# A change to a kernel

A Trainium2 kernel in Tile. Each change is traced through the code before it is run; then its result is given, and at the end why.

## The inputs

From the reference program:

~~~python
D_MODEL = 1024
BATCH = 1
SEQ = 2048
DEPTH = 1
HEAD_DIM = 64
N_Q_HEADS = 8
N_KV_HEADS = 2
GQA_GROUP = N_Q_HEADS // N_KV_HEADS
D_ATTN = N_Q_HEADS * HEAD_DIM
D_KV = N_KV_HEADS * HEAD_DIM
N_CONV_GROUPS = 8
D_CONV = D_MODEL - D_ATTN
D_MIX = D_ATTN + D_CONV
D_IN = D_ATTN + 2 * D_KV + 3 * D_CONV
WINDOW = 128
BLOCK = 128
CONV_WIDTH = 3
D_FF = 2816
ROPE_THETA = 10000.0
EPS = 1e-6
N_MOD = 6
kernel_name = "hybrid_swa_shortconv_convffn_adaln"
_drawn_inputs = setup_inputs
def setup_inputs(seed: int = 0) -> dict:
    key = jax.random.key(seed)
    ks = jax.random.split(key, 20)
    f32 = jnp.float32
    nrm = lambda k, shape, scale: (jax.random.normal(k, shape, f32) * scale)
    gain = lambda k, shape: 1.0 + 0.05 * jax.random.normal(k, shape, f32)
    L = DEPTH
    return {
        "x": jax.random.normal(ks[0], (BATCH, SEQ, D_MODEL), f32),
        "c": jax.random.normal(ks[1], (BATCH, D_MODEL), f32),
        "positions": jnp.arange(SEQ, dtype=jnp.int32)[None, :]
                     + jax.random.randint(ks[2], (BATCH, 1), 0, 4096, dtype=jnp.int32),
        "ada_w": nrm(ks[3], (L, D_MODEL, N_MOD * D_MODEL), 0.5 * D_MODEL ** -0.5),
        "ada_b": nrm(ks[4], (L, N_MOD * D_MODEL), 0.02),
        "norm1_g": gain(ks[5], (L, D_MODEL)),
        "w_in": nrm(ks[6], (L, D_MODEL, D_IN), D_MODEL ** -0.5),
        "b_in": nrm(ks[7], (L, D_IN), 0.02),
        "conv_w": nrm(ks[8], (L, CONV_WIDTH, D_CONV), CONV_WIDTH ** -0.5),
        "attn_sinks": nrm(ks[9], (L, N_Q_HEADS), 0.5),
        "out_norm_attn_g": gain(ks[10], (L, D_ATTN)),
        "out_norm_conv_g": gain(ks[11], (L, D_CONV)),
        "w_o": nrm(ks[12], (L, D_MIX, D_MODEL), D_MIX ** -0.5),
        "norm2_g": gain(ks[13], (L, D_MODEL)),
        "w_up": nrm(ks[14], (L, D_MODEL, 2 * D_FF), D_MODEL ** -0.5),
        "ffn_conv_w": nrm(ks[15], (L, CONV_WIDTH, D_FF), CONV_WIDTH ** -0.5),
        "ffn_conv_b": nrm(ks[16], (L, D_FF), 0.02),
        "w_down": nrm(ks[17], (L, D_FF, D_MODEL), D_FF ** -0.5),
        "final_norm_g": gain(ks[18], (D_MODEL,)),
    }
def setup_inputs(seed=0):
    import zlib
    import numpy as np
    out = dict(_drawn_inputs(seed))
    spreads = {}
    factors = {'b_in': 4.135,
     'attn_sinks': 8.0,
     'out_norm_attn_g': 5.268,
     'out_norm_conv_g': 5.306,
     'norm2_g': 3.662,
     'ffn_conv_b': 8.0}
    for name, (base, spread) in spreads.items():
        noise = np.random.default_rng([zlib.crc32(name.encode()), seed]).standard_normal(out[name].shape)
        drawn = base * np.exp(spread * noise) if base else spread * noise
        out[name] = __import__('jax').numpy.asarray(drawn.astype(out[name].dtype))
    for name, factor in factors.items():
        out[name] = (out[name] * factor).astype(out[name].dtype)
    return out
~~~

## The kernel

This version passes the check below.

~~~python
import contextlib
import concourse.bass as bass
import concourse.tile as tile
from concourse import mybir
from concourse.masks import make_identity
F32 = mybir.dt.float32
F32R = mybir.dt.float32r
I32 = mybir.dt.int32
AF = mybir.ActivationFunctionType
ALU = mybir.AluOpType
PSUM = bass.MemoryType.PSUM
DRAM = bass.MemoryType.DRAM
D = 1024
S = 2048
FF = 2816
NFF = FF // 128
T = 512
NQ = S // T
NB = T // 128
EPS = 1e-6
MAGIC = 12582912.0
INV2PI = 0.15915494309189535
PI_F = 3.1415925
TWO_PI = (6.28125, 0.00193023681640625, 5.066394805908203e-06, 3.968374517882012e-09)
INV_FREQ = [
    '0x1.0000000000000p+0', '0x1.7ff2220000000p-1', '0x1.1feb340000000p-1', '0x1.afd1360000000p-2',
    '0x1.43d1360000000p-2', '0x1.e5a8480000000p-3', '0x1.6c310e0000000p-3', '0x1.111aee0000000p-3',
    '0x1.99999a0000000p-4', '0x1.33281c0000000p-4', '0x1.ccab860000000p-5', '0x1.59742a0000000p-5',
    '0x1.030dc40000000p-5', '0x1.8486a00000000p-6', '0x1.235a720000000p-6', '0x1.b4f7e20000000p-7',
    '0x1.47ae140000000p-7', '0x1.eb73600000000p-8', '0x1.7089380000000p-8', '0x1.145cee0000000p-8',
    '0x1.9e7c6e0000000p-9', '0x1.36d21a0000000p-9', '0x1.d22a500000000p-10', '0x1.5d931c0000000p-10',
    '0x1.0624de0000000p-10', '0x1.8929180000000p-11', '0x1.26d42c0000000p-11', '0x1.ba2e4c0000000p-12',
    '0x1.4b96be0000000p-12', '0x1.f150280000000p-13', '0x1.74eea60000000p-13', '0x1.17a8e40000000p-13',
]
PACK = [('b_in', 18), ('g1n', 8), ('g2n', 8), ('gf', 8), ('ga', 4), ('gc', 4), ('cw', 12),
        ('fw', 3 * NFF), ('fb', NFF), ('ada_b', 48), ('sink', 8), ('freq', 1)]
OFF = {}
_o = 0
for _n, _w in PACK:
    OFF[_n] = _o
    _o += _w
NP = _o
def body(tc, xT, pos, pk_d, c_d, ada_d, w_in, w_o, w_up, w_dn, outT):
    nc = tc.nc
    with tc.tile_pool(name="cst", bufs=1) as cst, \
         tc.tile_pool(name="sb", bufs=1) as sb, \
         tc.tile_pool(name="ps", bufs=1, space=PSUM) as pp, \
         tc.tile_pool(name="dr", bufs=1, space=DRAM) as dr:
        build(nc, tc, cst, sb, pp, dr, xT, pos, pk_d, c_d, ada_d, w_in, w_o, w_up, w_dn, outT)
def build(nc, tc, cst, sb, pp, dr, xT, pos, pk_d, c_d, ada_d, w_in, w_o, w_up, w_dn, outT):
    act = nc.scalar.activation
    vec = nc.vector
    pool = nc.gpsimd
    dma = nc.sync.dma_start
    static = [True]
    def mm(*a, **k):
        i = nc.tensor.matmul(*a, **k)
        if static[0]:
            tc.keep_in_program_order(i)
    def transpose(*a):
        i = nc.tensor.transpose(*a)
        if static[0]:
            tc.keep_in_program_order(i)
    PBUFS = {'ps': 2, 'sc': 2, 'tr': 2, 'pv': 1}
    def ps_tile(tag='ps'):
        return pp.tile([128, 512], F32, tag=tag, name=tag, bufs=PBUFS[tag])
    def aux_tile():
        return pp.tile([128, 512], F32, tag="aux", name="aux", bufs=1)
    TAGS = {'h': (1024, 8), 'y': (1024, 8), 'qs': (1024, 4), 'pp': (1024, 2), 'pt': (512, 6),
            'wr': (1024, 3), 'wh': (1024, 2), 'wl': (1024, 2), 'xa': (512, 3), 'sq': (512, 2), 'st': (512, 2),
            'rq': (512, 4), 'cv': (512, 2), 'cz': (514, 2), 'xr': (512, 2),
            'ya': (2048, 1), 'yc': (2048, 1), 'kt': (2560, 1), 'vt': (1280, 1)}
    def t(tag, shape=None, dt=F32):
        n, bufs = TAGS[tag]
        return sb.tile(shape or [128, n], dt, tag=tag, name=tag, bufs=bufs)
    pk = cst.tile([128, NP], F32, name="pk")
    nc.scalar.dma_start(pk, pk_d)
    def col(name, i, n=1):
        return pk[:, OFF[name] + i:OFF[name] + i + n]
    ident = cst.tile([128, 128], F32, name="ident")
    make_identity(nc, ident)
    ones = cst.tile([128, 128], F32, name="ones")
    vec.memset(ones, 1.0)
    sel = [t('pt', [128, 4, 128]) for _ in range(2)]
    for c in range(2):
        for i in range(4):
            s_ = sel[c][:, :, 32 * i:32 * i + 32]
            src = ident.rearrange("p (b f) -> p b f", b=4)
            if c == 1 and i % 2 == 0:
                pool.tensor_scalar(out=s_, in0=src, scalar1=-1.0, scalar2=None, op0=ALU.mult)
            else:
                pool.tensor_copy(s_, src)
    mask = cst.tile([128, 256], F32, name="mask")
    vec.memset(mask, 0.0)
    pool.affine_select(out=mask, in_=mask, pattern=[[1, 256]], compare_op=ALU.is_ge, fill=-1e30,
                       base=-1, channel_multiplier=-1)
    pool.affine_select(out=mask, in_=mask, pattern=[[-1, 256]], compare_op=ALU.is_ge, fill=-1e30,
                       base=128, channel_multiplier=1)
    negs = col('sink', 0, 8)
    vec.tensor_scalar(out=negs, in0=negs, scalar1=-1.0, scalar2=None, op0=ALU.mult)
    fwh = col('fw', 0, 4 * NFF)
    vec.tensor_scalar(out=fwh, in0=fwh, scalar1=0.5, scalar2=None, op0=ALU.mult)
    zh = cst.tile([128, 4, 2], F32, name="zh")
    vec.memset(zh, 0.0)
    gh = cst.tile([128, NFF, 2], F32, name="gh")
    vec.memset(gh, 0.0)
    s1 = cst.tile([128, 8], F32, name="s1")
    sh1 = cst.tile([128, 8], F32, name="sh1")
    g1 = cst.tile([128, 8], F32, name="g1")
    s2 = cst.tile([128, 8], F32, name="s2")
    sh2 = cst.tile([128, 8], F32, name="sh2")
    g2 = cst.tile([128, 8], F32, name="g2")
    x1d = dr.tile([8, 128, S], F32, name="x1d")
    rpd = dr.tile([3, 128, 512], F32, name="rpd")
    cr = cst.tile([128, 1024], F32, name="cr")
    def load_c():
        dma(cr, c_d.broadcast_to([128, 1024]))
        th = t('y')
        act(th, cr, AF.Tanh, scale=0.5)
        CRP = 0
        if CRP:
            pool.tensor_tensor(out=th, in0=th, in1=cr, op=ALU.mult)
            pool.tensor_tensor(out=cr, in0=th, in1=cr, op=ALU.add)
        else:
            vec.scalar_tensor_tensor(out=cr, in0=th, scalar=1.0, in1=cr, op0=ALU.add, op1=ALU.mult)
    def ada_dot(raw, o):
        return vec.tensor_tensor_reduce(out=raw, in0=raw, in1=cr, op0=ALU.mult, op1=ALU.add, scale=0.5, scalar=0.0, accum_out=o)
    ON_POOL = (4, 5, 6, 7)
    LAG = 2
    TAB = 2
    XRP = ()
    def ada_in(j, spare):
        if j in (1, 6):
            kt = t('kt')
            parts = [kt[:, 0:1024], kt[:, 1024:2048]]
        elif j == 4:
            parts = [spare, t('vt')[:, 0:1024]]
        else:
            parts = [t('pp' if j in (0, 5) else 'qs') for _ in range(2)]
        for i, r in enumerate(parts):
            lastd[0] = tc.keep_in_program_order(dma(r, ada_d[(8, 0)[i] + j]))
        return parts
    tail_ = [None]
    lastd = [None]
    def pin(f):
        with tc.issue_after(tail_[0].ins) if tail_[0] is not None else contextlib.nullcontext():
            i = f()
        tail_[0] = i[0] if isinstance(i, tuple) else i
        return tail_[0]
    def ada_a(j, raw):
        pin(lambda: ada_dot(raw[0], s1[:, j:j + 1]))
        if j in ON_POOL:
            pool.tensor_tensor(out=raw[1], in0=raw[1], in1=cr, op=ALU.mult)
            act(raw[1], raw[1], AF.Copy, scale=0.5, accum_out=sh1[:, j:j + 1])
        vec.tensor_tensor(out=s1[:, j:j + 1], in0=s1[:, j:j + 1], in1=col('ada_b', 8 + j), op=ALU.add)
        vec.scalar_tensor_tensor(out=s1[:, j:j + 1], in0=s1[:, j:j + 1], scalar=1.0, in1=col('g1n', j),
                                 op0=ALU.add, op1=ALU.mult)
    def ada_b(j, raw):
        if j not in ON_POOL:
            pin(lambda: ada_dot(raw[1], sh1[:, j:j + 1]))
        vec.tensor_tensor(out=sh1[:, j:j + 1], in0=sh1[:, j:j + 1], in1=col('ada_b', j), op=ALU.add)
    def reduce_angle(a, kk, r, tmp=None):
        eng = vec if tmp is None else pool
        def once(dst, src):
            eng.tensor_scalar(out=kk, in0=src, scalar1=INV2PI, scalar2=MAGIC, op0=ALU.mult, op1=ALU.add)
            eng.tensor_scalar(out=kk, in0=kk, scalar1=-MAGIC, scalar2=None, op0=ALU.add)
            for i, p in enumerate(TWO_PI):
                s = src if i == 0 else dst
                if tmp is None:
                    vec.scalar_tensor_tensor(out=dst, in0=kk, scalar=-p, in1=s, op0=ALU.mult, op1=ALU.add)
                else:
                    pool.tensor_scalar(out=tmp, in0=kk, scalar1=-p, scalar2=None, op0=ALU.mult)
                    pool.tensor_tensor(out=dst, in0=tmp, in1=s, op=ALU.add)
        eng.tensor_scalar(out=a, in0=a, scalar1=col('freq', 0), scalar2=None, op0=ALU.mult)
        once(r, a)
        once(a, r)
        eng.tensor_scalar(out=a, in0=a, scalar1=PI_F, scalar2=-PI_F, op0=ALU.min, op1=ALU.max)
    def cos_of(a, eng):
        eng.tensor_tensor(out=a, in0=a, in1=a, op=ALU.mult)
        eng.tensor_scalar(out=a, in0=a, scalar1=-2.0, scalar2=1.0, op0=ALU.mult, op1=ALU.add)
    def rope_first():
        w = t('sq')
        ang, kk, r, cs_ = (w[:, 128 * i:128 * i + 128] for i in range(4))
        pos0 = t('cz', [128, 514], I32)[:, 0:128]
        for b in range(4):
            dma(pos0[32 * b:32 * b + 32], pos[0:1, 128 * b:128 * b + 128].broadcast_to([32, 128]))
        vec.tensor_copy(ang, pos0)
        reduce_angle(ang, kk, r)
        act(cs_, ang, AF.Sin, scale=0.5)
        act(r, ang, AF.Sin)
        cos_of(cs_, vec)
        yield
        cs = cst.tile([128, 2, 512], F32, tag="cs", name="cs")
        for c, src in enumerate((cs_, r)):
            p = ps_tile('tr')
            for b in range(4):
                mm(p[:, 128 * b:128 * b + 128], sel[c][:, b], src, start=True, stop=True)
            act(cs[:, c], p, AF.Copy)
        yield cs
    def rope_tables():
        posi = t('pt', dt=I32)
        for g in range(4):
            dma(posi[32 * g:32 * g + 32], pos[g:g + 1].broadcast_to([32, 512]))
        ya, yb = t('y'), t('y')
        ang, kk, r1, r3 = ya[:, 0:512], ya[:, 512:1024], yb[:, 0:512], yb[:, 512:1024]
        pool.tensor_copy(ang, posi)
        reduce_angle(ang, kk, r1, r3)
        act(r1, ang, AF.Sin)
        act(r3, ang, AF.Sin, scale=0.5)
        cos_of(r3, pool)
        pool.tensor_scalar(out=kk, in0=r1, scalar1=-1.0, scalar2=None, op0=ALU.mult)
        for i, a in enumerate((r3, r1, kk)):
            dma(rpd[i], a)
    def ada_rest(i, c):
        dst, base = ((g1, 16), (sh2, 24), (s2, 32), (g2, 40))[i]
        for m in (2 * c, 2 * c + 1):
            raw = t('wr')
            dma(raw, ada_d[base + m])
            ada_dot(raw, dst[:, m:m + 1])
        o = dst[:, 2 * c:2 * c + 2]
        vec.tensor_tensor(out=o, in0=o, in1=col('ada_b', base + 2 * c, 2), op=ALU.add)
        if i == 2:
            vec.scalar_tensor_tensor(out=o, in0=o, scalar=1.0, in1=col('g2n', 2 * c, 2), op0=ALU.add, op1=ALU.mult)
    def rstd_cols(s, n, name='r4', bufs=2):
        m = s.shape[-1] // 128
        p = aux_tile()
        for c in range(m):
            mm(p[:, 2 * c:2 * c + 2], s[:, c * 128:(c + 1) * 128], ones[:, 0:2], start=True, stop=True)
        v = p[:, 0:2 * m:2]
        r = cst.tile([128, m], F32, tag=name, name=name, bufs=bufs)
        q = cst.tile([128, m], F32, tag='q4', name='q4', bufs=2)
        act(r, v, AF.Sqrt, scale=1.0 / n)
        vec.reciprocal(r, r)
        vec.tensor_tensor(out=q, in0=r, in1=r, op=ALU.mult)
        vec.scalar_tensor_tensor(out=q, in0=v, scalar=-0.5 / n, in1=q, op0=ALU.mult, op1=ALU.mult)
        vec.scalar_tensor_tensor(out=r, in0=q, scalar=1.5, in1=r, op0=ALU.add, op1=ALU.mult)
        return r
    diag = [None]
    def spread(r4, tag='st'):
        m = r4.shape[-1]
        g = t('sq')[:, 0:128 * m]
        diag[0] = vec.tensor_tensor(out=g.rearrange("p (m t) -> p m t", m=m), in0=ident.unsqueeze(1).to_broadcast([128, m, 128]),
                          in1=r4.unsqueeze(2).to_broadcast([128, m, 128]), op=ALU.mult)
        p = aux_tile()[:, 0:128 * m]
        mm(p, ones, g, start=True, stop=True)
        r = t(tag)[:, 0:128 * m]
        act(r, p, AF.Copy)
        return r
    class SumSq:
        def __init__(self, n):
            self.s = None
            self.n = n
            self.i = 0
        def add(self, src):
            if self.i == 0:
                self.s = t('st')
                self.r = None
                act(self.s, src, AF.Square)
            else:
                q = t('sq')
                act(q, src, AF.Square)
                vec.scalar_tensor_tensor(out=self.s, in0=q, scalar=EPS * self.n / 128 if self.i == 1 else 0.0,
                                         in1=self.s, op0=ALU.add, op1=ALU.add)
            self.i += 1
        def cols(self):
            self.r = rstd_cols(self.s, self.n)
        def rstd(self):
            if self.r is None:
                self.cols()
            return spread(self.r)
    def split(hi, lo, src, lo_eng):
        act(hi, src, AF.Copy)
        return lo_eng.tensor_tensor(out=lo, in0=src, in1=hi.bitcast(F32), op=ALU.subtract)
    def weights(src, tags=('wh', 'wl'), raw=None, hold=False):
        if raw is None:
            raw = t('wr')
        i = dma(raw, src)
        if hold:
            tc.keep_in_program_order(i)
        hi = t(tags[0], dt=F32R)
        lo = t(tags[1], dt=F32R)
        split(hi, lo, raw, pool)
        return hi, lo
    def mm3(p, w, k, a_hi, a_lo, first, last):
        wh = w[0][:, k * 128:(k + 1) * 128]
        wl = w[1][:, k * 128:(k + 1) * 128]
        mm(p, wh, a_hi, start=first, stop=False)
        mm(p, wh, a_lo, start=False, stop=False)
        mm(p, wl, a_hi, start=False, stop=last)
    lohi = (slice(0, 64), slice(64, 128))
    prev_k = [None]
    prev_v = [None]
    def norm1_stats(q):
        ss = SumSq(D)
        for k in range(8):
            xt = t('xa')
            i = dma(xt, xT[k][:, q * T:(q + 1) * T])
            if k == 0:
                tc.keep_in_program_order(i)
            ss.add(xt)
        return ss
    def norm1(q, r):
        h = []
        for k in range(8):
            xt = t('xa')
            dma(xt, xT[k][:, q * T:(q + 1) * T])
            vec.tensor_tensor(out=xt, in0=xt, in1=r, op=ALU.mult)
            act(xt, xt, AF.Identity, scale=s1[:, k:k + 1], bias=sh1[:, k:k + 1])
            hk = t('h', dt=F32R)
            split(hk[:, 0:T], hk[:, T:2 * T], xt, vec)
            h.append(hk)
        return h
    def start():
        ss = SumSq(D)
        xs = []
        CPOS = 3
        for k in range(8):
            xt = t(('rq', 'cv', 'cv', 'xr', 'xa', 'xr', 'xa', 'xa')[k])
            dma(xt, xT[k][:, 0:T])
            if k == CPOS:
                load_c()
            ss.add(xt)
            xs.append(xt)
        order = (4, 0, 1, 5, 2, 3)
        ps = {j: ps_tile(tg) for j, tg in zip(order, ('ps', 'ps', 'sc', 'sc', 'pv', 'tr'))}
        w = {}
        h = []
        done = {j: 0 for j in order}
        big = [t(tg) for tg in ('ya', 'yc')]
        spare = [b[:, 1024 * i:1024 * i + 1024] for b in big for i in range(2)]
        raws = {}
        SEQ = 'a0 w0 w1 w2 a1 w3 w4 a2 w5 a3 a4 a5 a6 a7'
        seq = SEQ.split()
        raw_w = [None, None, None] + spare[:3]
        def load(upto):
            while seq:
                s = seq.pop(0)
                i = int(s[1])
                if s[0] == 'a':
                    raws[i] = ada_in(i, spare[3])
                    if i == upto:
                        break
                else:
                    w[order[i]] = weights(w_in[order[i]], ('wh', 'wl') if i < 2 else ('y', 'y'), raw_w[i], True)
        load(1)
        los = []
        WARM = (0, 3, 4)
        def warm(n):
            if n:
                p = ps_tile('tr')
                for _ in range(n):
                    mm(p[:, 0:256], ones, mask, start=True, stop=True)
        warm(WARM[0])
        ss.cols()
        warm(WARM[1])
        r = ss.rstd()
        tail_[0] = diag[0]
        warm(WARM[2])
        ada_a(0, raws[0])
        ada_b(0, raws.pop(0))
        def feed(upto, tiles):
            for j in tiles:
                for kk in range(done[j], upto):
                    mm3(ps[j], w[j], kk, h[kk][:, 0:T], h[kk][:, T:2 * T], kk == 0, kk == 7)
                done[j] = upto
        AVAIL = 1, 1, 1, 2, 2, 3
        for k in range(8):
            if k + 2 < 8:
                load(k + 2)
            xt = xs[k]
            pin(lambda: vec.tensor_tensor(out=xt, in0=xt, in1=r, op=ALU.mult))
            act(xt, xt, AF.Identity, scale=s1[:, k:k + 1], bias=sh1[:, k:k + 1])
            hk = t('h', dt=F32R)
            ORD = 0
            if k + 1 < 8:
                ada_a(k + 1, raws[k + 1])
            if ORD and k + 1 < 8:
                ada_b(k + 1, raws.pop(k + 1))
            los.append(pin(lambda: split(hk[:, 0:T], hk[:, T:2 * T], xt, vec)))
            if not ORD and k + 1 < 8:
                ada_b(k + 1, raws.pop(k + 1))
            h.append(hk)
            feed(k, [j for i, j in enumerate(order) if AVAIL[i] <= k])
        GK = 3
        tab = rope_first()
        with tc.issue_after(los[GK].ins):
            next(tab)
        feed(8, order)
        return h, ps, next(tab)
    def steps(h, j, out):
        w = weights(w_in[j])
        p = ps_tile()
        for k in range(8):
            mm3(p, w, k, h[k][:, 0:T], h[k][:, T:2 * T], k == 0, k == 7)
            if k < 7:
                yield
        out(p)
        yield
    def evac_bias(p, j, tag):
        o = t(tag)
        act(o, p, AF.Identity, bias=col('b_in', j))
        return o
    def rope(raw, cs, mode=0):
        m = [pool if mode >> i & 1 else vec for i in range(3)]
        sw = t('sq')
        for i in range(4):
            dma(sw[32 * i:32 * i + 32], raw[32 * (i ^ 1):32 * (i ^ 1) + 32])
        m[0].tensor_tensor(out=raw, in0=raw, in1=cs[:, 0], op=ALU.mult)
        m[1].tensor_tensor(out=sw, in0=sw, in1=cs[:, 1], op=ALU.mult)
        m[2].tensor_tensor(out=raw, in0=raw, in1=sw, op=ALU.add)
        return raw
    def fdma(o, i):
        dma(o.bitcast(F32), i.bitcast(F32))
    RK = (2, 0, 0, 0)
    RQ = ((0, 0, 0, 0),) * 4
    SQ = ((0, 0, 1, 1),) + ((0, 0, 0, 0),) * 3
    class Attn:
        def __init__(self, q):
            self.q = q
            if q == 0:
                self.cs = cs0
            else:
                self.cs = cst.tile([128, 2, 512], F32, tag="cs", name="cs")
                for i in range(4):
                    for c, a in enumerate((0, 2 if i % 2 == 0 else 1)):
                        dma(self.cs[32 * i:32 * i + 32, c], rpd[a][32 * q:32 * q + 32])
            self.qs = [None] * 4
            self.P = {}
            self.pts = {}
            self.ya = None
        def k_out(self, p):
            kr = rope(evac_bias(p, 4, 'rq'), self.cs, RK[self.q])
            kt = self.kt = t('kt', [128, 2, 2, 640], F32R)
            for kv in range(2):
                own, oth = lohi[kv], lohi[1 - kv]
                split(kt[own, kv, 0, 128:640], kt[own, kv, 1, 128:640], kr[own], vec)
                act(kt[oth, kv, 0, 128:640], kr[own], AF.Copy)
                vec.tensor_tensor(out=kt[oth, kv, 1, 128:640], in0=kr[own], in1=kt[own, kv, 0, 128:640].bitcast(F32),
                                  op=ALU.subtract)
            if self.q > 0:
                fdma(kt[:, :, :, 0:128], prev_k[0])
            if self.q < NQ - 1:
                prev_k[0] = cst.tile([128, 2, 2, 128], F32R, tag="hk", name="hk")
                fdma(prev_k[0], kt[:, :, :, 512:640])
        def q_out(self, j):
            def f(p):
                qr = rope(evac_bias(p, j, 'rq'), self.cs, RQ[self.q][j])
                qt = self.qs[j] = t('qs', [128, 2, 512], F32R)
                for hh in range(2):
                    own, oth = lohi[hh], lohi[1 - hh]
                    split(qt[own, hh], qt[oth, hh], qr[own], pool if SQ[self.q][j] else vec)
            return f
        def v_out(self, p):
            self.vr = evac_bias(p, 5, 'rq')
        def v_fin(self):
            vt = self.vt = t('vt', [128, 5, 2, 2, 64], F32R)
            p = ps_tile('tr')
            for b in range(NB):
                transpose(p[:, b * 128:(b + 1) * 128], self.vr[:, b * 128:(b + 1) * 128], ident)
            pv = p.rearrange("p (b k d) -> p b k d", b=4, k=2)
            act(vt[:, 1:5, :, 0], pv, AF.Copy)
            vec.tensor_tensor(out=vt[:, 1:5, :, 1], in0=pv, in1=vt[:, 1:5, :, 0].bitcast(F32), op=ALU.subtract)
            if self.q > 0:
                fdma(vt[:, 0], prev_v[0])
            if self.q < NQ - 1:
                prev_v[0] = cst.tile([128, 2, 2, 64], F32R, tag="hv", name="hv")
                fdma(prev_v[0], vt[:, 4])
        def geo(self, g):
            kv, b = divmod(g, NB)
            first = self.q == 0 and b == 0
            return kv, b, 128 if first else 256, 128 if first else 128 * b
        def scores(self, g):
            kv, b, nk, k0 = self.geo(g)
            msk = mask[:, 256 - nk:]
            P = self.P[g] = t('pp', [128, 4, 256])
            mx, nm, den, es = (cst.tile([128, 4], F32, tag=n, name=n, bufs=2) for n in ('mx', 'nm', 'den', 'es'))
            for half in range(2):
                p = ps_tile('sc')
                for hh in range(2):
                    hd = kv * 4 + half * 2 + hh
                    lhs = self.qs[hd // 2][:, hd % 2, b * 128:(b + 1) * 128]
                    o = p[:, hh * 256:hh * 256 + nk]
                    for c in range(2):
                        mm(o, lhs, self.kt[:, kv, c, k0:k0 + nk], start=(c == 0), stop=(c == 1))
                for hh in range(2):
                    i = half * 2 + hh
                    vec.tensor_tensor_reduce(out=P[:, i, 0:nk], in0=p[:, hh * 256:hh * 256 + nk], in1=msk,
                                             op0=ALU.add, op1=ALU.max,
                                             scale=1.0, scalar=-3.0e38, accum_out=mx[:, i:i + 1])
            vec.scalar_tensor_tensor(out=nm, in0=mx, scalar=-0.125, in1=negs[:, kv * 4:kv * 4 + 4],
                                     op0=ALU.mult, op1=ALU.min)
            vec.tensor_tensor(out=es, in0=nm, in1=negs[:, kv * 4:kv * 4 + 4], op=ALU.subtract)
            for i in range(4):
                act(P[:, i, 0:nk], P[:, i, 0:nk], AF.Exp, bias=nm[:, i:i + 1], scale=0.125,
                    accum_out=den[:, i:i + 1])
            act(es, es, AF.Exp)
            vec.tensor_tensor(out=den, in0=den, in1=es, op=ALU.add)
            vec.reciprocal(den, den)
            for i in range(4):
                vec.tensor_scalar(out=P[:, i, 0:nk], in0=P[:, i, 0:nk], scalar1=den[:, i:i + 1], scalar2=None,
                                  op0=ALU.mult)
        def trans(self, g):
            kv, b, nk, k0 = self.geo(g)
            P = self.P.pop(g)
            self.pts[g] = []
            for kb in range(nk // 128):
                p = ps_tile('tr')
                for i in range(4):
                    transpose(p[:, i * 128:(i + 1) * 128], P[:, i, kb * 128:(kb + 1) * 128], ident)
                hi = t('pt', dt=F32R)
                lo = t('pt', dt=F32R)
                split(hi, lo, p, vec)
                self.pts[g].append((hi, lo))
        def pv(self, g):
            kv, b, nk, k0 = self.geo(g)
            pts = self.pts.pop(g)
            p = ps_tile('pv')
            for kb, pt in enumerate(pts):
                vs = self.vt[:, k0 // 128 + kb, kv].rearrange("p a d -> p (a d)")
                for i in range(2):
                    mm(p, vs, pt[i], start=(kb == 0 and i == 0), stop=(kb == len(pts) - 1 and i == 1))
            if self.ya is None:
                self.ya = t('ya', [128, 4, 512])
            sh = t('pt')
            own, oth = lohi[kv], lohi[1 - kv]
            act(sh[own], p[oth], AF.Copy)
            vec.tensor_tensor(out=self.ya[own, :, b * 128:(b + 1) * 128],
                              in0=p[own].rearrange("p (j t) -> p j t", j=4),
                              in1=sh[own].rearrange("p (j t) -> p j t", j=4), op=ALU.add)
    def conv_steps(q, h, yc, ss):
        for j in range(4):
            with tc.issue_after(tail_[0].ins) if q == 0 and j == 0 else contextlib.nullcontext(), \
                 tc.issue_after(lastd[0].ins) if q == 0 and j == 0 else contextlib.nullcontext():
                ada_rest(q, j)
            res = {}
            z = t('cz')
            vec.tensor_copy(z[:, 0:2], zh[:, j])
            def xs_out(p):
                res['xs'] = evac_bias(p, 14 + j, 'cv')
            def gb_out(p):
                vec.scalar_tensor_tensor(out=z[:, 2:], in0=p, scalar=col('b_in', 6 + j), in1=res['xs'],
                                         op0=ALU.add, op1=ALU.mult)
                vec.tensor_copy(zh[:, j], z[:, 512:514])
                cv = res['cv'] = t('cv')
                vec.tensor_scalar(out=cv, in0=z[:, 0:512], scalar1=col('cw', j), scalar2=None, op0=ALU.mult)
                for i in (1, 2):
                    vec.scalar_tensor_tensor(out=cv, in0=z[:, i:i + 512], scalar=col('cw', 4 * i + j), in1=cv,
                                             op0=ALU.mult, op1=ALU.add)
            def gc_out(p):
                vec.scalar_tensor_tensor(out=yc[:, j], in0=p, scalar=col('b_in', 10 + j), in1=res['cv'],
                                         op0=ALU.add, op1=ALU.mult)
            yield from steps(h, 14 + j, xs_out)
            if j == 3:
                for i in range(3):
                    ss.add(yc[:, i])
            yield from steps(h, 6 + j, gb_out)
            yield from steps(h, 10 + j, gc_out)
        ss.add(yc[:, 3])
    def group_split(y, gname, r):
        out = []
        for j in range(4):
            vec.scalar_tensor_tensor(out=y[:, j], in0=y[:, j], scalar=col(gname, j), in1=r,
                                     op0=ALU.mult, op1=ALU.mult)
            o = t('y', dt=F32R)
            split(o[:, 0:T], o[:, T:2 * T], y[:, j], vec)
            out.append(o)
        return out
    def out_half(ps, part, dp, ys, hook=None):
        w = weights(w_o[dp, part])
        for dd in range(2):
            if dd == 1 and hook is not None:
                hook()
            for k in range(4):
                mm3(ps[2 * dp + dd], w, 4 * dd + k, ys[k][:, 0:T], ys[k][:, T:2 * T],
                    part == 0 and k == 0, part == 1 and k == 3)
    def out_res(q, p, d, ss):
        tok = slice(q * T, (q + 1) * T)
        xr = t('xr')
        dma(xr, xT[d][:, tok])
        vec.scalar_tensor_tensor(out=xr, in0=p, scalar=g1[:, d:d + 1], in1=xr, op0=ALU.mult, op1=ALU.add)
        dma(x1d[d][:, tok], xr)
        ss.add(xr)
    r2 = [None] * NQ
    def norm2_store(q, ss):
        r2[q] = rstd_cols(ss.s, D, f'n2{q}', 1)
    def run(gen):
        for _ in gen:
            pass
    def chain(*gens):
        for g in gens:
            yield from g
    def norm2_steps(hf, h2):
        rb = []
        for b in range(2):
            rb.append(spread(r2[2 * hf + b]))
        xtags = ('xa', 'xa', 'xa', 'pt', 'pt') if hf == 0 else ('xr', 'xr', 'sq', 'sq')
        for k in range(8):
            if k < 7:
                tg = 'h' if k < 4 else 'qs' if k < 6 else 'pp'
                hi = t(tg, dt=F32R)
                lo = t(tg, dt=F32R)
                hb = [(hi[:, b * T:(b + 1) * T], lo[:, b * T:(b + 1) * T]) for b in range(2)]
            else:
                hb = [(t('pt', dt=F32R), t('pt', dt=F32R)) for b in range(2)]
            h2.append(hb)
            for b in range(2):
                xt = t(xtags[(2 * k + b) % len(xtags)])
                c0 = (2 * hf + b) * T
                dma(xt, x1d[k][:, c0:c0 + T])
                vec.tensor_tensor(out=xt, in0=xt, in1=rb[b], op=ALU.mult)
                act(xt, xt, AF.Identity, scale=s2[:, k:k + 1], bias=sh2[:, k:k + 1])
                split(hb[b][0], hb[b][1], xt, vec if hf == 0 and k % 2 else pool)
                yield
    h, ps0, cs0 = start()
    ss2 = None
    for q in range(NQ):
        A = Attn(q)
        yc = t('yc', [128, 4, 512])
        ssc = SumSq(D // 2)
        conv = conv_steps(q, h, yc, ssc)
        if q == 0:
            A.k_out(ps0[4])
            A.q_out(0)(ps0[0])
            A.q_out(1)(ps0[1])
            A.v_out(ps0[5])
            A.q_out(2)(ps0[2])
            A.q_out(3)(ps0[3])
            fill = conv
            LP0 = (24, 10), (2, 2, 1), (8, 6)
            lead, per, post = LP0
        else:
            run(steps(h, 4, A.k_out))
            run(steps(h, 0, A.q_out(0)))
            norm2_store(q - 1, ss2)
            run(steps(h, 1, A.q_out(1)))
            run(steps(h, 5, A.v_out))
            fill = chain(steps(h, 2, A.q_out(2)), steps(h, 3, A.q_out(3)), conv)
            LP1 = (10, 14), (3, 3, 2), (10, 6)
            lead, per, post = LP1
        def adv(n):
            for _ in range(n):
                next(fill, None)
        adv(lead[0])
        A.scores(0)
        adv(6)
        A.v_fin()
        adv(lead[1] - 6)
        n = 2 * NB
        for g in range(n + 1):
            if g < n - 1:
                A.scores(g + 1)
            adv(per[0])
            if q == 0 and g == TAB:
                rope_tables()
            if g == 5 and q < NQ - 1:
                ss1 = norm1_stats(q + 1)
            if g == 8 and q < NQ - 1:
                ss1.cols()
            if g > 0:
                A.pv(g - 1)
                adv(per[1])
            if g < n:
                A.trans(g)
                adv(per[2])
        ssa = SumSq(D // 2)
        for j in range(4):
            ssa.add(A.ya[:, j])
        adv(post[0])
        ssa.cols()
        adv(post[1])
        ya8 = group_split(A.ya, 'ga', ssa.rstd())
        run(fill)
        ps = [ps_tile(tg) for tg in ('ps', 'ps', 'sc', 'sc', 'tr', 'tr')]
        out_half(ps, 0, 0, ya8)
        ssc.cols()
        yc8 = []
        out_half(ps, 0, 1, ya8, hook=lambda: yc8.extend(group_split(yc, 'gc', ssc.rstd())))
        if q < NQ - 1:
            r1 = ss1.rstd()
        out_half(ps, 0, 2, ya8)
        if q < NQ - 1:
            h = norm1(q + 1, r1)
        else:
            h2 = []
            run(norm2_steps(0, h2))
        ss2 = SumSq(D)
        for dp in range(4):
            if dp == 3:
                ps += [ps_tile(tg) for tg in ('pv', 'ps')]
                out_half(ps, 0, 3, ya8)
            out_half(ps, 1, dp, yc8)
            for d in (2 * dp, 2 * dp + 1):
                out_res(q, ps[d], d, ss2)
    static[0] = True
    def up_steps(j, h2, blocks, res, f=None, mixed=False):
        w = weights(w_up[j])
        fh, fl = f or (t('y', dt=F32R), t('y', dt=F32R))
        res.append((fh, fl))
        pgs = [ps_tile('sc') for b in blocks]
        us = []
        def gate_out(b, p):
            G = t('cz')
            vec.tensor_copy(G[:, 0:2], gh[:, j])
            act(G[:, 2:], p, AF.Copy)
            vec.tensor_copy(gh[:, j], G[:, 512:514])
            u = t('xa')
            act(u, p, AF.Identity, scale=fwh[:, 2 * NFF + j:2 * NFF + j + 1],
                bias=fwh[:, 3 * NFF + j:3 * NFF + j + 1])
            for i in (0, 1):
                vec.scalar_tensor_tensor(out=u, in0=G[:, i:i + 512],
                                         scalar=fwh[:, i * NFF + j:i * NFF + j + 1], in1=u,
                                         op0=ALU.mult, op1=ALU.add)
            th = t('cv')
            act(th, u, AF.Tanh)
            vec.scalar_tensor_tensor(out=u, in0=th, scalar=1.0, in1=u, op0=ALU.add, op1=ALU.mult)
            us.append(u)
        def val_out(b, p, u):
            sl = slice(b * T, (b + 1) * T)
            vec.tensor_tensor(out=u, in0=u, in1=p, op=ALU.mult)
            split(fh[:, sl], fl[:, sl], u, vec)
        if mixed:
            wv = weights(w_up[NFF + j])
            pvs = [ps_tile('tr') for b in blocks]
            for k in range(8):
                for ww, pp_ in ((w, pgs), (wv, pvs)):
                    for b, p in zip(blocks, pp_):
                        mm3(p, ww, k, h2[k][b][0], h2[k][b][1], k == 0, k == 7)
                        yield
            for b, p in zip(blocks, pgs):
                gate_out(b, p)
            for b, p, u in zip(blocks, pvs, us):
                val_out(b, p, u)
            return
        for b, p in zip(blocks, pgs):
            for k in range(8):
                mm3(p, w, k, h2[k][b][0], h2[k][b][1], k == 0, k == 7)
                if k == 7:
                    gate_out(b, p)
                yield
        w = weights(w_up[NFF + j])
        for i, b in enumerate(blocks):
            p = ps_tile('tr')
            for k in range(8):
                mm3(p, w, k, h2[k][b][0], h2[k][b][1], k == 0, k == 7)
                if k == 7:
                    val_out(b, p, us[i])
                yield
    def down_weights(j):
        return weights(w_dn[j], ('y', 'y'))
    nd = [0]
    def down_ps(n=T):
        nd[0] += 1
        return ps_tile(('ps', 'ps', 'pv')[nd[0] % 3])[:, 0:n]
    def down_mm(p, fw, d, b, c0, n, first, last):
        sl = slice(b * T + c0, b * T + c0 + n)
        for i, ((fh, fl), w) in enumerate(fw):
            wh, wl = (a[:, d * 128:(d + 1) * 128] for a in w)
            mm(p, wh, fh[:, sl], start=(first and i == 0), stop=False)
            mm(p, wh, fl[:, sl], start=False, stop=False)
            mm(p, wl, fh[:, sl], start=False, stop=(last and i == len(fw) - 1))
    def down_acc(p, d, acc, b, c0, n):
        a = acc[b][d][:, c0:c0 + n]
        vec.scalar_tensor_tensor(out=a, in0=p, scalar=g2[:, d:d + 1], in1=a, op0=ALU.mult, op1=ALU.add)
        return a
    def downs(fw, acc, blocks=(0, 1)):
        for b in blocks:
            for d in range(8):
                p = down_ps()
                down_mm(p, fw, d, b, 0, T, True, True)
                down_acc(p, d, acc, b, 0, T)
                yield
    def weave(a, na, b, nb, lead):
        done = 0
        for i in range(na):
            next(a, None)
            want = max(0, i + 1 - lead) * nb // (na - lead)
            while done < want:
                next(b, None)
                done += 1
        run(a)
        run(b)
    def store(a, d, r, col0, n, on_pool=False, q=None):
        if on_pool:
            act(a, a, AF.Copy, scale=col('gf', d))
            pool.tensor_tensor(out=a, in0=a, in1=r, op=ALU.mult)
        else:
            vec.scalar_tensor_tensor(out=a, in0=a, scalar=col('gf', d), in1=r, op0=ALU.mult, op1=ALU.mult)
        (q or dma)(outT[d][:, col0:col0 + n], a)
    def final_steps(hf, b, acc, on_pool=False):
        ss = SumSq(D)
        for d in range(8):
            ss.add(acc[b][d])
        yield
        r = rstd_cols(ss.s, D)
        yield
        r = spread(r)
        yield
        for d in range(8):
            store(acc[b][d], d, r, (2 * hf + b) * T, T, on_pool)
            yield
    def acc_tiles():
        yb = [t(tg, [128, 4, 512]) for tg in ('ya', 'yc', 'kt')]
        rq = [t('rq') for _ in range(4)]
        return [[yb[d // 4][:, d % 4] for d in range(8)], [yb[2][:, d] if d < 4 else rq[d - 4] for d in range(8)]]
    def load_acc(hf, b, acc):
        for d in range(8):
            c0 = (2 * hf + b) * T
            dma(acc[b][d], x1d[d][:, c0:c0 + T])
    last = NFF - 2
    acc = acc_tiles()
    for b in range(2):
        load_acc(0, b, acc)
    res = []
    run(up_steps(0, h2, (0, 1), res))
    norm2_store(NQ - 1, ss2)
    wd = down_weights(0)
    for j in range(1, NFF - 1):
        d = downs([(res[-1], wd)], acc)
        weave(up_steps(j, h2, (0, 1), res), 32, d, 16, 4)
        wd = down_weights(j)
    d = downs([(res[-1], wd)], acc)
    h2n = []
    n2 = norm2_steps(1, h2n)
    u = up_steps(NFF - 1, h2, (0, 1), res, mixed=True)
    for i in range(32):
        next(u, None)
        if i % 2 == 1:
            next(n2, None)
        if i >= 2 and i % 2 == 0:
            next(d, None)
    run(u)
    run(d)
    run(n2)
    h2 = h2n
    wd = down_weights(NFF - 1)
    d = downs([(res[-1], wd)], acc)
    weave(up_steps(0, h2, (0, 1), res), 32, d, 16, 12)
    wd = down_weights(0)
    u = up_steps(1, h2, (0, 1), res)
    fin = [final_steps(0, b, acc) for b in range(2)]
    for i in range(32):
        if i in (1, 10, 16):
            next(fin[0])
        if i == 17:
            run(fin[0])
            load_acc(1, 0, acc)
        if i == 18:
            next(fin[1])
        next(u, None)
    run(u)
    d = downs([(res[-2], wd)], acc)
    wd = down_weights(1)
    d = chain(d, downs([(res[-1], wd)], acc))
    u = up_steps(2, h2, (0, 1), res)
    for i in range(32):
        if i in (9, 14):
            next(fin[1])
        if i == 15:
            run(fin[1])
            load_acc(1, 1, acc)
        next(u, None)
        for _ in range(1 if 7 <= i < 15 else 2 if i >= 21 else 0):
            next(d, None)
    run(u)
    run(d)
    wd = down_weights(2)
    d = downs([(res[-1], wd)], acc)
    for j in range(3, last):
        weave(up_steps(j, h2, (0, 1), res), 32, d, 16, 4)
        wd = down_weights(j)
        d = downs([(res[-1], wd)], acc)
    weave(chain(up_steps(last, h2, (0,), res), up_steps(last + 1, h2, (0,), res)), 32, d, 16, 4)
    fs = res[-2:]
    fw = [(fs[0], down_weights(last)), (fs[1], down_weights(last + 1))]
    weave(up_steps(last, h2, (1,), res, fs[0]), 16, downs(fw, acc, (0,)), 8, 8)
    fin = final_steps(1, 0, acc, True)
    u = up_steps(last + 1, h2, (1,), res, fs[1])
    for i in range(16):
        if i in (1, 11, 15):
            next(fin, None)
        next(u, None)
    run(u)
    run(fin)
    n = T // 2
    NPE = (3, 3)
    POOL0 = (6, 7)
    POOL1 = (2, 5)
    def piece(i, lead, hooks):
        c0 = i * n
        sq = t('st')[:, 0:n]
        tot = (aux_tile() if i == 0 else ps_tile('pv'))[:, 0:n]
        parts = []
        todo = []
        pl = [ps_tile(tg)[:, 0:n] for tg in ('ps', 'ps', 'sc', 'sc', 'tr', 'pv')[:lead]]
        for d in range(lead):
            down_mm(pl[d], fw[:1], d, 1, c0, n, True, False)
        for d in range(8):
            if d in hooks:
                hooks[d]()
            if d < lead:
                p = pl[d]
                down_mm(p, fw[1:], d, 1, c0, n, False, True)
            else:
                p = ps_tile(('ps', 'ps', 'sc', 'tr')[d % 4])[:, 0:n]
                down_mm(p, fw, d, 1, c0, n, True, True)
            a = down_acc(p, d, acc, 1, c0, n)
            parts.append(a)
            if d == 0:
                act(sq, a, AF.Square)
                continue
            q = t('sq')[:, 0:n]
            act(q, a, AF.Square)
            if d < 8 - NPE[i]:
                vec.scalar_tensor_tensor(out=sq, in0=q, scalar=EPS * D / 128 if d == 1 else 0.0, in1=sq,
                                         op0=ALU.add, op1=ALU.add)
                if d == 7 - NPE[i]:
                    todo.append(sq)
            else:
                todo.append(q)
                if len(todo) > 2:
                    mm(tot, ones, todo[len(todo) - 3], start=(len(todo) == 3), stop=False)
        return tot, todo, parts
    def close(tot, todo):
        m = max(0, len(todo) - 2)
        for i in range(m, len(todo)):
            mm(tot, ones, todo[i], start=(i == 0), stop=(i == len(todo) - 1))
    def rstd_wide(v):
        r = t('cv')[:, 0:n]
        q = t('cv')[:, 0:n]
        act(r, v, AF.Sqrt, scale=1.0 / D)
        vec.reciprocal(r, r)
        vec.tensor_tensor(out=q, in0=r, in1=r, op=ALU.mult)
        vec.scalar_tensor_tensor(out=q, in0=v, scalar=-0.5 / D, in1=q, op0=ALU.mult, op1=ALU.mult)
        vec.scalar_tensor_tensor(out=r, in0=q, scalar=1.5, in1=r, op0=ALU.add, op1=ALU.mult)
        return r
    tot, todo, parts = piece(0, 6, {})
    HK = 2
    tot1, todo1, parts1 = piece(1, 0, {HK: lambda: close(tot, todo)})
    close(tot1, todo1)
    r = rstd_wide(tot)
    for d in range(8):
        store(parts[d], d, r, 3 * T, n, d in POOL0)
    r = rstd_wide(tot1)
    for d in range(8):
        store(parts1[d], d, r, 3 * T + n, n, d in POOL1, nc.scalar.dma_start if d % 2 else None)
def pack_inputs(i):
    import numpy as np
    f = np.float32
    g = {k: np.asarray(v) for k, v in i.items()}
    def cols(v):
        return np.ascontiguousarray(v.reshape(-1, 128).T)
    head = np.arange(64)
    perm = np.concatenate([np.concatenate([j * 64 + head, (4 + j) * 64 + head]) for j in range(4)])
    pk = np.concatenate([
        cols(g['b_in'][0]), cols(g['norm1_g'][0]), cols(g['norm2_g'][0]), cols(g['final_norm_g']),
        cols(g['out_norm_attn_g'][0][perm]), cols(g['out_norm_conv_g'][0]),
        cols(g['conv_w'][0]), cols(g['ffn_conv_w'][0]), cols(g['ffn_conv_b'][0]), cols(g['ada_b'][0]),
        np.broadcast_to(g['attn_sinks'][0][None], (128, 8)),
        np.tile(np.array([float.fromhex(v) for v in INV_FREQ], f), 4)[:, None],
    ], axis=1)
    assert pk.shape == (128, NP)
    def stat(w):
        K, N = w.shape
        return np.ascontiguousarray(w.reshape(K // 128, 128, N // 128, 128).transpose(2, 1, 0, 3)).reshape(
            N // 128, 128, K)
    w_o = g['w_o'][0]
    w_o = np.concatenate([w_o[:512][perm], w_o[512:]], axis=0)
    w_o = w_o.reshape(2, 4, 128, 4, 2, 128).transpose(3, 0, 2, 4, 1, 5).reshape(4, 2, 128, 1024)
    a = dict(
        xT=g['x'][0].T.reshape(8, 128, S),
        pos=g['positions'].reshape(4, 512),
        pk=pk, c=g['c'], ada=g['ada_w'][0].T.reshape(48, 128, 1024),
        w_in=stat(g['w_in'][0]), w_o=w_o, w_up=stat(g['w_up'][0]),
        w_dn=g['w_down'][0].reshape(NFF, 128, D),
    )
    return {k: np.ascontiguousarray(v) for k, v in a.items()}
def kernel(**inputs):
    import numpy as np
    import concourse.bacc as bacc
    from concourse.bass_utils import run_bass_kernel_spmd
    arrays = pack_inputs(inputs)
    nc = bacc.Bacc("TRN2", target_bir_lowering=False, num_devices=1)
    args = [nc.dram_tensor(n, a.shape, mybir.dt.from_np(a.dtype), kind="ExternalInput").ap()
            for n, a in arrays.items()]
    outT = nc.dram_tensor("outT", (8, 128, S), F32, kind="ExternalOutput").ap()
    with tile.TileContext(nc, schedule_with_timeline_sim=True) as tc:
        body(tc, *args, outT)
    r = run_bass_kernel_spmd(nc, [arrays], core_ids=[0])
    y = r.results[0]["outT"].reshape(D, S)
    return np.ascontiguousarray(y.T).reshape(1, S, D)
~~~

## The check

Each version is built for the chip and then run in the instruction-level simulator with its race detector on. The run must end, and the outputs must be finite and agree with the reference within bounds. A version can fail by a data race, a semaphore race, a deadlock, NaN or inf, wrong values, a read of memory that it has not written, or a refusal by the build. The simulator fills memory that was never written with NaN and refuses most reads of bytes that still belong to an earlier tile. Tile gives a tile its slot at its first write; tiles of one tag take their slots in the order in which the code first writes them, while other ready work may be reordered; a deadlock over slots is found when the kernel is built. The race detector takes semaphore waits and drains, with what follows from them, as order. Queue order serves between TensorE's matmuls and transposes, except in the row-tile case below; on another engine it does not order a compute instruction's write after an earlier compute instruction's read, whatever the distance. It also counts as data races, when nothing orders them, two engines on one PSUM bank and 32-partition quadrant, reads included; two matmuls from different row tiles of one tiling mode into one bank and quadrant; and two Pool instructions in which different Q7 cores both read or both write the same 16 partitions, the cores being counted from each operand's start partition. A wait on an engine's compute instruction covers its earlier compute instructions. Most reads of SBUF or PSUM bytes last written under another tensor's name are refused, padding included.

## Change 1, to the kernel above

~~~diff
--- before.py
+++ after.py
@@ -226,7 +226,9 @@
         p = aux_tile()
         for c in range(m):
             mm(p[:, 2 * c:2 * c + 2], s[:, c * 128:(c + 1) * 128], ones[:, 0:2], start=True, stop=True)
-        v = p[:, 0:2 * m:2]
+        return rstd_of(p[:, 0:2 * m:2], n, name, bufs)
+    def rstd_of(v, n, name='r4', bufs=2):
+        m = v.shape[-1]
         r = cst.tile([128, m], F32, tag=name, name=name, bufs=bufs)
         q = cst.tile([128, m], F32, tag='q4', name='q4', bufs=2)
         act(r, v, AF.Sqrt, scale=1.0 / n)
@@ -692,6 +694,7 @@
             for d in (2 * dp, 2 * dp + 1):
                 out_res(q, ps[d], d, ss2)
     static[0] = True
+    tanh_ = [None]
     def up_steps(j, h2, blocks, res, f=None, mixed=False):
         w = weights(w_up[j])
         fh, fl = f or (t('y', dt=F32R), t('y', dt=F32R))
@@ -711,7 +714,7 @@
                                          scalar=fwh[:, i * NFF + j:i * NFF + j + 1], in1=u,
                                          op0=ALU.mult, op1=ALU.add)
             th = t('cv')
-            act(th, u, AF.Tanh)
+            tanh_[0] = act(th, u, AF.Tanh)
             vec.scalar_tensor_tensor(out=u, in0=th, scalar=1.0, in1=u, op0=ALU.add, op1=ALU.mult)
             us.append(u)
         def val_out(b, p, u):
@@ -880,6 +883,8 @@
             next(fin, None)
         next(u, None)
     run(u)
+    with tc.issue_after(tanh_[0].ins):
+        act(cst.tile([128, 1], F32, name="pre"), ones[:, 0:1], AF.Sqrt)
     run(fin)
     n = T // 2
     NPE = (3, 3)
@@ -888,7 +893,7 @@
     def piece(i, lead, hooks):
         c0 = i * n
         sq = t('st')[:, 0:n]
-        tot = (aux_tile() if i == 0 else ps_tile('pv'))[:, 0:n]
+        tot = aux_tile() if i == 0 else ps_tile('pv')
         parts = []
         todo = []
         pl = [ps_tile(tg)[:, 0:n] for tg in ('ps', 'ps', 'sc', 'sc', 'tr', 'pv')[:lead]]
@@ -917,30 +922,26 @@
                     todo.append(sq)
             else:
                 todo.append(q)
-                if len(todo) > 2:
-                    mm(tot, ones, todo[len(todo) - 3], start=(len(todo) == 3), stop=False)
         return tot, todo, parts
     def close(tot, todo):
-        m = max(0, len(todo) - 2)
-        for i in range(m, len(todo)):
-            mm(tot, ones, todo[i], start=(i == 0), stop=(i == len(todo) - 1))
-    def rstd_wide(v):
-        r = t('cv')[:, 0:n]
-        q = t('cv')[:, 0:n]
-        act(r, v, AF.Sqrt, scale=1.0 / D)
-        vec.reciprocal(r, r)
-        vec.tensor_tensor(out=q, in0=r, in1=r, op=ALU.mult)
-        vec.scalar_tensor_tensor(out=q, in0=v, scalar=-0.5 / D, in1=q, op0=ALU.mult, op1=ALU.mult)
-        vec.scalar_tensor_tensor(out=r, in0=q, scalar=1.5, in1=r, op0=ALU.add, op1=ALU.mult)
-        return r
+        for c in range(n // 128):
+            for i, x in enumerate(todo):
+                mm(tot[:, 2 * c:2 * c + 2], x[:, c * 128:(c + 1) * 128], ones[:, 0:2],
+                   start=(i == 0), stop=(i == len(todo) - 1))
+        return rstd_of(tot[:, 0:n // 64:2], D)
     tot, todo, parts = piece(0, 6, {})
-    HK = 2
-    tot1, todo1, parts1 = piece(1, 0, {HK: lambda: close(tot, todo)})
-    close(tot1, todo1)
-    r = rstd_wide(tot)
+    HK = 5
+    r4 = []
+    tot1, todo1, parts1 = piece(1, 0, {HK: lambda: r4.append(close(tot, todo))})
+    R0 = 0
+    if R0:
+        r = spread(r4[0], 'cv')
+    s4 = close(tot1, todo1)
+    if not R0:
+        r = spread(r4[0], 'cv')
     for d in range(8):
         store(parts[d], d, r, 3 * T, n, d in POOL0)
-    r = rstd_wide(tot1)
+    r = spread(s4, 'cv')
     for d in range(8):
         store(parts1[d], d, r, 3 * T + n, n, d in POOL1, nc.scalar.dma_start if d % 2 else None)
 def pack_inputs(i):
~~~

### Trace

1. The hunks in order.
- Hunk 1: `rstd_cols` is split; its tail becomes `rstd_of(v, n, name, bufs)` with `m = v.shape[-1]`. Tags `r4`, `q4` in `cst` (2 slots each), `aux` in PSUM.
- Hunks 2 and 3: the Tanh of `gate_out` is recorded in `tanh_[0]`.
- Hunk 4: a new Sqrt from `ones[:, 0:1]` into a `cst` tile `pre`, issued after the last Tanh.
- Hunk 5: `tot` is the whole [128, 512] `aux` or `pv` tile.
- Hunk 6: the in-loop `mm(tot, ones, todo[len(todo) - 3], ...)` goes. `close` now sums all of `todo` and calls `rstd_of`. `rstd_wide` goes, `HK` becomes 5, `spread(..., 'cv')` is called twice. Tags `sq` (2 slots), `st` (2), `cv` (2), `aux` (1), `pv` (1).

2. Hunk 1. Old `m = s.shape[-1] // 128` is 4 for a 512-wide `s`; `p[:, 0:8:2]` has 4 columns, so the new `m` is 4 as well. The instructions for existing callers are unchanged.

3. Hunks 2 to 4. `act` returns the instruction, as `split` and `ada_dot` results are used with `.ins` elsewhere. `tanh_[0]` is set by `gate_out` before `run(u)` ends. `ones` is written by `vec.memset(ones, 1.0)`; `pre` is SBUF, fp32, never read. Among the ScalarE instructions around it are the Tanh, `act(hi, src, AF.Copy)` in `val_out` and the `store` copies. Nothing reads `pre` and no other tile uses its slot, so the edge from its Sqrt to the earlier-written Tanh adds no cycle. The Trainium skill, ScalarE: Activation LUTs, states that the back end places a table load before each activation that needs one, so the values stay right.

4. Hunk 6, `piece(0, 6, {})` run by hand, `n = 256`, `NPE[0] = 3`, so `8 - NPE[i] = 5`.
- d = 0: `act(sq, a, AF.Square)` into the `st` tile, `continue`.
- d = 1 to 4: `q = t('sq')[:, 0:n]`, squared, read at once by `vec.scalar_tensor_tensor(out=sq, in0=q, ...)`. At d = 4, `d == 7 - NPE[i]` holds and `todo = [sq]`.
- d = 5: q5 takes an `sq` slot, `todo = [sq, q5]`.
- d = 6: q6 takes the other slot, `todo = [sq, q5, q6]`.
- d = 7: q7 is written by `act(q, a, AF.Square)` and needs a slot, `todo = [sq, q5, q6, q7]`.

`TAGS` gives `'sq': (512, 2)`: two slots.

5. How the passing version frees a slot for q7. At d = 6 `len(todo) == 3` issues `mm(tot, ones, todo[0], start=True)`, reading the `st` tile. At d = 7 the code writes q7 and then `mm(tot, ones, todo[1])`, reading q5. That matmul depends on q5 and the previous matmul only, not on q7. It runs, q5 is released, q7 takes its slot. The old `close` then reads `todo[2]` and `todo[3]`. At most two `sq` tiles have to be live.

6. Can q5 or q6 be released before q7 is written in the new version? Their only readers are in `close`:
`for c in range(n // 128): for i, x in enumerate(todo): mm(tot[:, 2 * c:2 * c + 2], x[:, c * 128:(c + 1) * 128], ones[:, 0:2], ...)`.
With `n // 128 = 2` the sequence is:
- c = 0: sq[0:128], q5[0:128], q6[0:128], q7[0:128] into `tot[:, 0:2]`;
- c = 1: sq[128:256], q5[128:256], q6[128:256], q7[128:256] into `tot[:, 2:4]`.

A tile's release depends on all its accessors. The last reader of q5 is matmul 6 of 8, that of q6 is matmul 7. Matmul 4 reads q7.

7. Could the c = 1 matmuls be moved ahead of matmul 4? `static[0] = True` is set before this part, and `mm` calls `tc.keep_in_program_order(i)` on each matmul under that flag. Matmul 6 therefore comes after matmul 4. The Trainium skill, PSUM — Partial Sum Buffer, states that matmuls start and complete in program order, and that a `first_mm` clears the bits of the whole bank on the quadrants written; matmul 5 with `start=True` writes the same bank as matmul 4, so moving it ahead would also break group c = 0. The cycle stands: writing q7 needs a free `sq` slot; a slot frees only after matmul 6 or 7; those follow matmul 4; matmul 4 needs q7 written. Three tiles must be live in two slots. This is a deadlock over slots, independent of timing, and the build finds it.

8. The hook adds a second blockage. `close(tot, todo)` is written at `HK = 5` of `piece(1, 0, ...)`, after `down_mm` for d = 0 to 4. PSUM tiles for these: `ps`, `ps`, `sc`, `tr`, `ps`; each is freed by `down_acc` on VectorE. The squares q1 to q4 of piece 1 also need `sq` slots, first written after q7 of piece 0, so they too wait behind `close`. The `pv` tile `tot1` is first written in its own `close`, after `pl[5]` has been read. `piece(1)` with `NPE[1] = 3` repeats step 6 with its own q5, q6, q7.

9. Remaining places. Values of `close`: output [128 tokens, 2 columns] is the sum over partitions, accumulated over four parts; group c = 0 ends before group c = 1 starts, and the second `start=True` clears bits but leaves columns 0:2 intact. `tot[:, 0:n // 64:2]` is columns 0 and 2, both written, `m = 2`. The eps term enters at d = 1 as `EPS * D / 128` per partition, giving `EPS * D` in the sum.

10. `spread(r4[0], 'cv')`: `g` is 256 wide in `sq`, `p = aux_tile()[:, 0:256]` needs the single `aux` slot, which `tot` gives up after `rstd_of` reads it, written earlier. `r4[0]` and `s4` fill the two `r4` slots; the earlier `r4` tile of `fin` was consumed by its `spread`. The two `cv` tiles fit two slots. In `rstd_of`, ScalarE and VectorE reads of `tot` are chained through `r` and `q`. With `rstd_wide` go only waits on its own tiles. Space grows by `pre` alone.

11. Weighing. Steps 2, 3, 9 and 10 close. Steps 6 and 7 give a slot cycle on `sq` that holds on every schedule in which the matmuls of `close` keep their written order, which `keep_in_program_order` imposes. It is met at build time, before any run, so the version is expected to fail by deadlock.

Verdict before the run: it deadlocks (chance of passing: 4 in 100).

### Result

The version deadlocked.

~~~text
DeadlockException: Deadlock detected!
Tile sq_17607 (needed by I-17608, InstActivation from kernel.py::917) is waiting for a slot of tag 'sq' (without tag= or offset=, a tile's tag is its name) of pool 'sb' (bufs=2); all of that tag's slots are held by sq_17587, sq_17597.
If the tiles on a line above must be live at the same time, raise bufs= for their tag or give some of them another tag.
  line 987, in kernel: with tile.TileContext(nc, schedule_with_timeline_sim=True) as tc:
~~~

## Trying a fix

Steps 4 to 7 found it: sq_17607 is likely q7 of `piece(0, 6, {})`, refused because q5 and q6 (sq_17587, sq_17597) fill bufs=2 until `close`. At most two squares may await `close`; `NPE` sets that for both pieces, without the space of a third slot.

~~~diff
--- before.py
+++ after.py
@@ -888,5 +888,5 @@
     run(fin)
     n = T // 2
-    NPE = (3, 3)
+    NPE = (2, 2)
     POOL0 = (6, 7)
     POOL1 = (2, 5)
~~~

With 2, `sq` absorbs d = 1 to 5 and only the squares of d = 6 and 7 await `close`, filling two slots. Piece 1's q1 then waits for the hook's matmuls; before those, `down_mm` for d = 4 needs only the `ps` slot that `down_acc` of d = 0 frees, so no cycle remains. Space and the eps term at d = 1 are unchanged. The remaining risk is a fault elsewhere in the change that the build stop hid. Chance of passing: 89 in 100.

The patched version passed the check.

The run confirms that two held squares per piece fit the two `sq` slots and that no later fault was hidden; the patched version was not run on a chip. For the check, the patch cures the fault. It moves the d = 5 square from the matmul sum to VectorE in both pieces and keeps the rest of the change. Drawing only the d = 5 square from `xr` is another place to mend, untested.

## Why change 1 failed

The rule comes from the code and the message: a tile keeps its slot until its last reader has run, so the tiles written before the first of those readers can run must fit the `bufs` of their tag. Before the change, `mm(tot, ones, todo[len(todo) - 3], ...)` read the d = 5 square whole, once, before any matmul read the d = 7 square.

On a chip. The build stops while the instructions are being ordered, so no program exists and nothing reaches a chip.

The trace in hindsight. Step 7 decided it, on the counts of steps 4 and 6, which hold. Step 3 inferred from other calls that `act` returns the instruction; the patched version keeps `tanh_[0].ins` and builds, which settles it. Of the further blockage in step 8, piece 1's own three held tiles are gone through the same line. Its q1 still needs an `sq` slot that the hook's `close` frees, but the matmuls before the hook do not need q1, so that wait closes no cycle, and step 8 was wrong to call the hook a second blockage. The pass also bears out steps 9 and 10 in the simulator, though no run tested those hunks alone.

To carry over. When a change defers the readers of tiles from inside a loop to a later function, count the tiles of each tag that must be written before the last reader of any one of them can run, in the enforced matmul order, and compare the count with that tag's `bufs`. Where the order of the reads is enforced, an outer loop over column chunks that reads every tile again keeps all of them live together.
